# A change to a kernel

A Trainium2 kernel in raw Bass. Each change is traced through the code before it is run; then its result is given, and at the end why.

## The inputs

From the reference program:

~~~python
D_MODEL = 2048
BATCH = 1
SEQ = 256
DEPTH = 1
DEC_BATCH = 8
DEC_SEQ = 8
PAST_LEN = 2048
PAGE_SIZE = 128
MIX_WIDTH = D_MODEL // 2
RWKV_HEAD_DIM = 64
RWKV_HEADS = MIX_WIDTH // RWKV_HEAD_DIM
DECAY_RANK = 64
AAA_RANK = 64
GATE_RANK = 128
SGU_CHUNK = 128
SGU_GROUPS = 8
SGU_GROUP_DIM = MIX_WIDTH // SGU_GROUPS
XATTN_HEADS = 4
XATTN_HEAD_DIM = MIX_WIDTH // XATTN_HEADS
MEM_LEN = 256
N_BRANCH = 3
D_FF = 11 * D_MODEL // 4
CONV_WIDTH = 3
RMS_EPS = 1e-6
LN_EPS = 1e-5
GN_EPS = 64e-5
N_SHIFT = 3 * MIX_WIDTH + DECAY_RANK + AAA_RANK + GATE_RANK
N_IN = N_SHIFT + 2 * MIX_WIDTH + MIX_WIDTH + N_BRANCH * D_MODEL
kernel_name = 'rwkv7_sgu_memxattn_gated_hybrid_step'
_drawn_inputs = setup_inputs
def setup_inputs(seed: int = 0) -> dict:
    key = jax.random.key(seed)
    ks = iter(jax.random.split(key, 48))
    f32 = jnp.float32
    L, D, W, F2 = DEPTH, D_MODEL, MIX_WIDTH, 2 * D_FF
    nrm = lambda shape, s: jax.random.normal(next(ks), shape, f32) * s
    gain = lambda shape: 1.0 + nrm(shape, 0.05)
    return {
        'x_prompt': nrm((BATCH, SEQ, D), 1.0),
        'x_sample': nrm((DEC_BATCH, DEC_SEQ, D), 1.0),
        'mem_prompt': nrm((BATCH, MEM_LEN, D), 1.0),
        'state_wkv': nrm((L, DEC_BATCH, RWKV_HEADS, RWKV_HEAD_DIM, RWKV_HEAD_DIM), 0.3),
        'state_shift': nrm((L, DEC_BATCH, N_SHIFT), 1.0),
        'cache_mem_k': nrm((L, DEC_BATCH, MEM_LEN, XATTN_HEADS, XATTN_HEAD_DIM), 1.0),
        'cache_mem_v': nrm((L, DEC_BATCH, MEM_LEN, XATTN_HEADS, XATTN_HEAD_DIM), 1.0),
        'state_ffn_conv': nrm((L, DEC_BATCH, CONV_WIDTH - 1, F2), 1.0),
        'g_pre_mix': gain((L, D)),
        'w_in': nrm((L, D, N_IN), D ** -0.5),
        'mu_shift': jax.random.uniform(next(ks), (L, N_SHIFT), f32),
        'w0': jax.random.uniform(next(ks), (L, W), f32, -5.0, -0.5),
        'w_decay': nrm((L, DECAY_RANK, W), DECAY_RANK ** -0.5),
        'a0': nrm((L, W), 0.5),
        'w_aaa': nrm((L, AAA_RANK, W), AAA_RANK ** -0.5),
        'w_gate': nrm((L, GATE_RANK, W), GATE_RANK ** -0.5),
        'k_k': 0.85 + nrm((L, W), 0.05),
        'k_a': gain((L, W)),
        'r_k': nrm((L, RWKV_HEADS, RWKV_HEAD_DIM), 0.1),
        'lnx_w': gain((L, W)),
        'lnx_b': nrm((L, W), 0.02),
        'sgu_g': gain((L, W)),
        'sgu_b': nrm((L, W), 0.02),
        'w_s': nrm((L, SGU_GROUPS, SGU_CHUNK, SGU_CHUNK), SGU_CHUNK ** -0.5),
        'b_s': 1.0 + nrm((L, SGU_GROUPS, SGU_CHUNK), 0.1),
        'g_mem': gain((L, D)),
        'w_mem_k': nrm((L, D, W), D ** -0.5),
        'w_mem_v': nrm((L, D, W), D ** -0.5),
        'w_branch': nrm((L, N_BRANCH, W, D), W ** -0.5),
        'w_out': nrm((L, D, D), D ** -0.5),
        'g_post_mix': gain((L, D)),
        'g_pre_ffn': gain((L, D)),
        'w_up': nrm((L, D, F2), D ** -0.5),
        'conv_w': nrm((L, CONV_WIDTH, F2), CONV_WIDTH ** -0.5),
        'conv_b': nrm((L, F2), 0.02),
        'w_down': nrm((L, D_FF, D), D_FF ** -0.5),
        'g_post_ffn': gain((L, D)),
    }
def setup_inputs(seed=0):
    import zlib
    import numpy as np
    out = dict(_drawn_inputs(seed))
    spreads = {}
    factors = {'lnx_b': 6.371, 'sgu_b': 2.835, 'conv_b': 3.433}
    for name, (base, spread) in spreads.items():
        noise = np.random.default_rng([zlib.crc32(name.encode()), seed]).standard_normal(out[name].shape)
        drawn = base * np.exp(spread * noise) if base else spread * noise
        out[name] = __import__('jax').numpy.asarray(drawn.astype(out[name].dtype))
    for name, factor in factors.items():
        out[name] = (out[name] * factor).astype(out[name].dtype)
    return out
~~~

## The kernel

This version passes the check below. Parts that the changes do not touch are left out, as marked.

~~~python
from contextlib import ExitStack, contextmanager
import concourse.bass as bass
from concourse import mybir
F32 = mybir.dt.float32
F32R = mybir.dt.float32r
ALU = mybir.AluOpType
ACT = mybir.ActivationFunctionType
AX_X = mybir.AxisListType.X
ds = bass.ds
P = 128
D = 2048
KD = D // P
TP, NB, TB = 256, 8, 8
TS = NB * TB
T = TP + TS
# ... lines 16 to 37 left out
U_BR = [66, 90, 114]
# ... lines 39 to 48 left out
for _name, _n in PARAMS:
    COL[_name] = _at
    _at += _n // P
NPRM = _at
class Prog:
# ... lines 54 to 59 left out
    def do(self, ins, name=None):
        name = name or self.own
        ins.then_inc(self.sem(name), 1)
        self.n[name] = self.n.get(name, 0) + 1
        self.eng.wait_ge(self.sem(name), self.value(name))
    @contextmanager
    def loop(self, start, end, per):
        with self.eng.Fori(start, end) as i:
# ... lines 68 to 71 left out
            before = dict(self.n)
            yield i
            got = {m: self.n[m] - before.get(m, 0) for m in self.n if self.n[m] != before.get(m, 0)}
# ... lines 75 to 78 left out
def hybrid_step(nc, A, O):
    ctx = ExitStack()
    with ctx:
        sems = {}
        def S(name):
            if name not in sems:
                sems[name] = ctx.enter_context(nc.semaphore(name))
            return sems[name]
# ... lines 87 to 100 left out
        wk = sb("work", [P, 5120])
# ... lines 102 to 113 left out
        bank = [ctx.enter_context(nc.psum_tensor(f"bank{i}", [P, 512], F32)) for i in range(8)]
# ... lines 115 to 140 left out
        def lin(c, k, i):
            return c if not k else k * i + c
        def load_unit(sp, src, c, k=0, i=0):
            if c >= 2 or k:
                count = lin(c - 1, k, i)
                if k:
                    count = sp.to_reg(count)
                    sp.wait_ge(S("hi_done"), 1)
                sp.wait_ge(S("hi_done"), count)
                sp.wait_ge(S("lo_done"), count)
            sp.dma_start(raw[c % 2][:, :].rearrange("p (k n) -> p k n", n=src.shape[2]), src)\
              .then_inc(S(f"raw_loaded{c % 2}"), 16)
        def pe_left(eng, c, k, i, parts_k):
            if c >= NS or k:
                eng.wait_ge(S("parts"), lin(parts_of(c - NS), parts_k, i))
        def hi_unit(act, c, k=0, i=0, pk=None):
            if c >= U_END:
                return
# ... lines 159 to 168 stand in the diff
        def bank_free(pe, t, k=0, i=0):
            if t >= 4:
                pe.wait_ge(S(f"tile_out{t % 4}"), lin(t // 4, k // 4, i))
        def three(pe, out, a_hi, a_lo, b_hi, b_lo, first, last):
            pe.matmul(out, a_hi, b_hi, start=first, stop=False)
            pe.matmul(out, a_hi, b_lo, start=False, stop=False)
            return pe.matmul(out, a_lo, b_hi, start=False, stop=last)
        def pe_group_steps(pe, u, t, xh, xl, units, uk=0, tk=0, i=0, chunks=None):
            for h in range(units):
                pe.wait_ge(S("hi_done"), lin(u + h + 1, uk, i))
                s = (u + h) % NS
                for c in range(2):
                    if h == 0:
                        bank_free(pe, t + c, tk, i)
                    out = bank[(t + c) % 4][:, 0:T]
                    for k in range(8):
# ... lines 185 to 191 left out
                    if c == 0:
                        pe.wait_ge(S("lo_done"), lin(u + h + 1, uk, i))
# ... lines 194 to 203 left out
        def tile_ready(eng, u, pk=0, i=0, part=2):
            eng.wait_ge(S("parts"), lin(parts_of(u) if part == 2 else parts_of(u) - 2 + part, pk, i))
# ... lines 206 to 306 left out
        def mem_hi_part(act, aa, k):
            act.wait_ge(S("mem_g"), k + 1)
            aa.do(act.activation(ah[:, 2 * k:2 * k + 2, 0:MEM], memg(k), ACT.Copy), "mem_hi")
        def entry_act(act, aa):
            act.wait_ge(S("gm_ps"), 1)
            aa.do(act.activation(gm, bank[7][:, 496:512], ACT.Copy), "gm_ready")
# ... lines 313 to 329 left out
        def entry_dve(dve, vv):
# ... lines 331 to 335 left out
            lo_unit(dve, 0)
# ... lines 337 to 340 left out
            lo_unit(dve, 1)
# ... lines 342 to 370 left out
        def parameters_act(act, aa):
            act.wait_ge(S("entry_ps"), 10)
            aa.do(act.activation(prm[:, 0:512], bank[4][:, :], ACT.Copy))
            aa.do(act.activation(prm[:, 512:NPRM], bank[5][:, 0:NPRM - 512], ACT.Copy))
            aa.do(act.activation(zz[:, 1400:1608], bank[5][:, 128:336], ACT.Copy), "prm_ready")
# ... lines 376 to 385 left out
        def mem_pe(pe):
            for u in range(16):
# ... lines 388 to 398 left out
                for tt in range(2):
                    t = 2 * g + tt
                    if u % 4 == 0:
                        bank_free(pe, t)
                    if tt and u < 2:
                        mem_turned(pe, 2 + 4 * u)
                        mem_turned(pe, 3 + 4 * u)
                    if tt and u == 6:
                        parameters_pe(pe)
                    r = slice(128 * tt, 128 * tt + 128)
                    for k in range(4):
                        kk = 4 * (u % 4) + k
                        if u < 4 and tt == 0 and k % 2 == 0:
# ... lines 412 to 415 left out
                    if tt == 0:
                        pe.wait_ge(S("lo_done"), u + 1)
# ... lines 418 to 425 left out
        def xn_hi_part(act, aa, c):
            act.wait_ge(S("x_g"), 4 * c + 4)
            tile_ready(act, 12 + c)
            aa.do(act.activation(ah[:, 4 * c:4 * c + 4, :], mix[:, 4 * c:4 * c + 4, :], ACT.Copy), "xn_hi")
# ... lines 430 to 433 left out
        def mem_act(act, aa):
            for u in range(16):
# ... lines 436 to 452 left out
                if u % 4 == 3:
                    for t in range(2 * (u // 4), 2 * (u // 4) + 2):
# ... lines 455 to 459 left out
                        act.activation(mkv_stage[t % 4], bank[t % 4][:, :], ACT.Copy, scale=rs[:, t % 2:t % 2 + 1])\
# ... lines 461 to 469 left out
        def mem_dve(dve, vv):
# ... lines 471 to 473 left out
            for u in range(16):
# ... lines 475 to 479 left out
                lo_unit(dve, u + 2)
# ... lines 481 to 503 left out
        def mem_pool(pool):
            for t in range(8):
                pool.wait_ge(S(f"tile_out{t % 4}"), t // 4 + 1)
                g, tt = t // 2, t % 2
                dst = O["mem_k"] if g < 2 else O["mem_v"]
                pool.dma_start(dst[128 * tt:128 * tt + 128, 512 * (g % 2):512 * (g % 2) + 512], mkv_stage[t % 4])\
# ... lines 510 to 514 left out
        ATT_P = [(f"ps{n}", f"pp{n}", f"po{n}") for n in range(8)]
# ... lines 516 to 528 left out
        for n in range(8):
            ORDER_RW += ([f"ps{n + 1}"] if n < 7 else []) + [f"pp{n}", f"po{n}"]
        ORDER_RW += ["wz", "wq"]
        AT_STEP, _n = {}, 0
        for name in ORDER_RW:
            _n += STEPS_RW.get(name, 0)
            AT_STEP[name] = _n
        ALL_W = 8 * UNITS_W
        assert AT_STEP["kt0"] >= 66 and _n <= ALL_W, (AT_STEP, ALL_W)
        class Beside:
# ... lines 539 to 546 left out
            def before(self, name):
                self.due(AT_STEP[name])
        def beside_act(act):
            def unit(n):
                hi_unit(act, U_W + n + 2)
            def group(g):
                for c in range(2):
                    b = (T_W + 2 * g + c) % 4
                    tile_ready(act, U_W + 2 * g + 1, part=c + 1)
                    if g < 4:
                        act.activation(q[:, 2 * g + c, 0:T], bank[b][:, 0:T], ACT.Copy).then_inc(S(f"tile_out{b}"), 1)
# ... lines 558 to 561 left out
                    act.activation(rw[:, k, 0:TP], bank[b][:, 0:TP], ACT.Copy, scale=keep_mu[:, k:k + 1])
                    act.activation(s8[:, :, 1:TB], p8[:, :, 1:TB], ACT.Copy, scale=keep_mu[:, k:k + 1])
                    act.activation(last_t.rearrange("p (s k) -> p s k", s=NB + 1)[:, :, k],
                                   bank[b][:, TP - 1:T].rearrange("p (s t) -> p s t", t=1)[:, 0:65:8, 0], ACT.Copy)\
                       .then_inc(S("rw_part"), 1)
            return Beside(1, unit, group)
        def beside_dve(dve):
            def unit(n):
                lo_unit(dve, U_W + n + 2)
# ... lines 571 to 585 left out
        s0t = qr[:, 896:1408].rearrange("p (b v) -> p b v", b=NB)
# ... lines 587 to 593 left out
        v_, alp, be, ka, rh, t_x, t_ad, t_bd, t_bo, t_rt, t_bk, ka_t, t_ck, bon = [wslot(n) for n in range(2, 16)]
# ... lines 595 to 598 left out
        y_, ym, ysq = t_x, zc[:, 0:T], zc[:, T:2 * T]
        cum, ldx, pt = be, ka, t_bk
        rk = t_bo
        kkv, av = rw[:, 24, 0:T], rw[:, 25, 0:T]
        sq = qr[:, 2316:2636]
        wlr = qr[:, 640:896]
        pend_p, pend_s = qr[:, 2176:2180], qr[:, 2180:2188]
        sp_out = qr[0:64, 2188:2316]
        s_out = zz[0:64, 640:1664]
        s0raw = zz[64:128, 640:1664]
        RING = (4, 5, 7)
        PR = {}
        for _n in ["bonus", "ABt", "ABs", "beCt", "beCs", "A2", "B2", "BCt", "BCs", "RT1", "B4", "vkt", "vks", "RT2", "s0t",
                   "Q", "QT", "Z0", "Z0s", "Q2", "QT2", "XB", "Z1", "QT4", "alT", "Z2", "z", "za", "ssq", "Z3", "X4", "St", "Ss",
                   "S1", "X1", "S2", "S4", "S3", "X", "g", "mean", "trp", "var", "tr0", "tr1"]:
            PR[_n] = len(PR)
# ... lines 615 to 628 stand in the diff
            pool.dma_start(O["shift_s"][0:102, :], sh_stage[KSH:128, 0:128]).then_inc(S("shift_stored"), 16)
            pool.dma_start(O["shift_s"][102:208, :], sh_stage[0:106, 128:256]).then_inc(S("shift_stored"), 16)
        def wkv_pool(pool, pp):
            def load_low(j):
                n = slice(128 * j, 128 * j + 128)
                pool.dma_start(wlr[0:64, 0:128], A["w_decay"][:, n]).then_inc(S("pair_in"), 16)
                pool.dma_start(wlr[64:128, 0:128], A["w_aaa"][:, n]).then_inc(S("pair_in"), 16)
            def load_state(j):
                for h in range(2):
                    dst = s0raw.rearrange("v (b h k) -> v b h k", b=NB, h=2)[:, :, h, :]
                    pool.dma_start(dst, A["state_wkv"][:, 2 * j + h].rearrange("b v k -> v b k")).then_inc(S("pair_in"), 16)
            def load_gate(j):
                pool.dma_start(wlr[:, 128:256], A["w_gate"][:, 128 * j:128 * j + 128]).then_inc(S("gate_in"), 16)
            pool.wait_ge(S("at_v"), 3 * NB)
            load_state(0)
            pool.wait_ge(S("heads_lo"), 2)
            load_low(0)
            load_gate(0)
            pool.wait_ge(S("at_ps"), at_base(NB) + 24 - 3)
            pp.do(pool.memset(mixf, 0.0), "mix_zero")
            for j in range(KW):
                pool.wait_ge(S("wkv_ps"), PS0 + NPR * j + PR["bonus"] + 1)
                load_low(min(j + 1, KW - 1))
                pool.wait_ge(S("wkv_ps"), PS0 + NPR * j + PR["s0t"] + 1)
                load_state(min(j + 1, KW - 1))
# ... lines 654 to 659 stand in the diff
                    src = s_out.rearrange("v (b h k) -> v b h k", b=NB, h=2)[:, :, h, :]
                    pool.dma_start(O["wkv_s"][:, 2 * j + h].rearrange("b v k -> v b k"), src).then_inc(S("state_stored"), 16)
                pool.dma_start(O["wkv_p"][2 * j:2 * j + 2].rearrange("h v k -> v h k"),
                               sp_out.rearrange("v (h k) -> v h k", h=2)).then_inc(S("state_stored"), 16)
                if j + 1 < KW:
                    pool.wait_ge(S("wkv_ps"), PS0 + NPR * (j + 1))
                    load_gate(j + 1)
                if j == 3:
                    pool.wait_ge(S("parts"), parts_of(U_BR[1] - 1))
                    for n, dst in enumerate((bh, bl)):
                        pool.dma_start(dst[:, :, :].rearrange("p k t -> p (k t)"), A["sgu_parts"][n]).then_inc(S("sgu_back"), 16)
        def row_(tile):
            return rw[:, slice(tile, tile + 1) if isinstance(tile, int) else ds(tile, 1), 0:T].rearrange("p k t -> p (k t)")
        def prepare_kk(dve, vv, j):
            vv.do(dve.tensor_scalar(kkv, row_(j + 8), pcol("k_k", j), None, ALU.mult))
            vv.do(dve.tensor_tensor(sq, kkv, kkv, ALU.mult), "kk_sq")
# ... lines 676 to 679 left out
        def prepare_shifted(dve, vv, j):
            vv.do(dve.tensor_tensor(ldx, cum, ldx, ALU.subtract), "logs")
            vv.do(dve.tensor_scalar(av, av, 0.5, 0.5, ALU.mult, ALU.add))
        def prepare_k(dve, vv, j, first=False):
            tmp = t_bd if first else row_(j + 15)
            vv.do(dve.tensor_scalar(tmp, av, -1.0, pcol("k_a", j), ALU.add, ALU.mult))
            vv.do(dve.scalar_tensor_tensor(out=row_(j + 8), in0=tmp, scalar=1.0, in1=row_(j + 8), op0=ALU.add, op1=ALU.mult))
# ... lines 687 to 695 left out
        def prepare_ops(dve, vv, j):
            vv.do(dve.tensor_tensor(ka, row_(j + 8), cum, ALU.mult))
            vv.do(dve.tensor_tensor(be, av, cum, ALU.mult))
            vv.do(dve.tensor_tensor(rh, row_(j), pt, ALU.mult), "ops_ready")
        def prepare_rest(dve, vv, j):
            vv.do(dve.scalar_tensor_tensor(out=rk, in0=row_(j), scalar=pcol("r_k", j), in1=row_(j + 8), op0=ALU.mult,
                                           op1=ALU.mult), "rk_ready")
# ... lines 703 to 705 left out
        def wkv_start_dve(dve, vv, beside):
# ... lines 707 to 711 left out
            vv.do(dve.memset(st_[0], 0.0), "ring_out")
            vv.do(dve.memset(st_[1], 0.0), "gated_out")
            for c in range(2):
                vv.do(dve.memset(gs[:, c, :], 0.0), "gate_free")
            beside.before("wq")
            dve.wait_ge(S("wkv_ps"), 3)
            vv.do(dve.tensor_scalar(sq, pbank("ssq")[:, 0:T], 1e-24, None, ALU.max), "ring_out")
# ... lines 719 to 724 left out
            prepare_al(dve, vv, 0)
            beside.due(AT_STEP["wq"] + 20)
            prepare_ops(dve, vv, 0)
            prepare_rest(dve, vv, 0)
            beside.due(10 ** 6)
            for t in range(4):
                dve.wait_ge(S(f"tile_out{t}"), 14 if t >= 2 else 15)
            dve.wait_ge(S("mix_zero"), 1)
        STEPS = {"bonus": 8, "A2": 3, "RT1": 3, "RT2": 3, "Q": 3, "XB": 3, "alT": 4, "Z3": 4, "S1": 3, "S2": 3, "S3": 3,
                 "g": 5, "mean": 2, "var": 1}
        HELD = {"alT": 4, "g": 3}
        STEPS = {PR[_n]: v for _n, v in STEPS.items()}
        assert sum(STEPS.values()) == 48, sum(STEPS.values())
        UNIT_END = [next(p for p in range(NPR) if sum(STEPS.get(x, 0) for x in range(p + 1)) >= 8 * (j + 1)) for j in range(6)]
        def wkv_dve(dve, vv, n):
# ... lines 740 to 746 stand in the diff
                    dve.wait_ge(S("wkv_ps"), PS0 + NPR * i + PR[name] + 1)
                def tt(o, a, b, op, sem=None):
                    vv.do(dve.tensor_tensor(o, a, b, op), sem)
                def plain(o, name, n=T):
                    ps(name)
                    vv.do(dve.tensor_copy(o[:, 0:n], pbank(name)[:, 0:n]), "ring_out")
                def plus(o, name, n=T):
                    ps(name)
                    tt(o[:, 0:n], o[:, 0:n], pbank(name)[:, 0:n], ALU.add, "ring_out")
                def c3(ap):
                    return ap.rearrange("p (c t) -> p c t", t=CH)
                def part(o, name, at, chunks, m, sem=None):
# ... lines 759 to 766 stand in the diff
                    part(t_ad, name, 0, cs, m_ad)
                    part(t_bd, name, k, cs, m_bd)
                    part(t_bo, name, k, states, m_bo, "ring_out")
                for name, cs in (("beCt", TURNED), ("beCs", UPRIGHT)):
                    k = 64 * len(cs)
                    ps(name)
                    vv.do(dve.tensor_copy(zc3[:, cs[0]:cs[-1] + 1, 0:64], c3(pbank(name)[:, 0:k])))
                    tt(zc3[:, cs[0]:cs[-1] + 1, 64:128], c3(pbank(name)[:, k:2 * k]), m_in[:, cs[0]:cs[-1] + 1, :], ALU.mult, "ring_out")
                tt(c5(t_rt), c5(t_ad), bmid(m_id[:, :], NC), ALU.add)
                plain(t_a2, "A2")
                plain(t_b2, "B2")
                for name, cs in (("BCt", TURNED), ("BCs", UPRIGHT)):
                    ps(name)
                    part(t_bk, name, 0, cs, m_st)
                    part(t_ck, name, 64 * len(cs), cs, m_in, "ring_out")
                weights_low(0)
# ... lines 783 to 788 stand in the diff
                plain(zc, "Z0", 512)
                ps("Z0s")
                vv.do(dve.tensor_copy(zc[:, 512:640], pbank("Z0s")[:, 0:128]), "ring_out")
                weights_low(1)
                plain(t_ad, "Q2", TP)
                plain(t_bd, "QT2", TP)
                plain(t_x, "XB")
                plus(zc, "Z1", 512)
                plain(t_rt, "QT4", TP)
                plus(zc, "Z2", 512)
                weights_low(2)
                ps("ssq")
                vv.do(dve.tensor_scalar(sq, pbank("ssq")[:, 0:T], 1e-24, None, ALU.max), "ring_out")
                plus(zc, "Z3", 512)
                ps("X4")
                tt(t_x[:, TP:T], t_x[:, TP:T], pbank("X4")[:, 0:64], ALU.add, "ring_out")
                prepare_logs(dve, vv, i + 1)
                ps("St")
                tt(c3(st_all[:, 0:128]), c3(pbank("St")[:, 0:128]), bc(pend_p[:, 0:2], CH), ALU.mult)
                tt(step_[:, 0:64], pbank("St")[:, 128:192], m_id[:, :], ALU.add, "ring_out")
                ps("Ss")
                tt(c3(st_all[:, 128:256]), c3(pbank("Ss")[:, 0:128]), bc(pend_p[:, 2:4], CH), ALU.mult)
                tt(c3(step_[:, 64:192]), c3(pbank("Ss")[:, 128:256]), bmid(m_id[:, :], 2), ALU.add, "ring_out")
                prepare_shifted(dve, vv, i + 1)
                dve.wait_ge(S("turned_out"), OUT0_A + N_OUT_A * i + OUT_A["s0t"] + 1)
                tt(sam, bmid(t_x[:, TP:T], NB), bc(m_e8[:, :], HD), ALU.mult)
                tt(vtm, bmid(v_t[:, TP:T], NB), bc(m_e8[:, :], HD), ALU.mult, "sam_ready")
                def state(c):
                    ps(f"S{c}")
                    vv.do(dve.scalar_tensor_tensor(out=st_[c], in0=pbank(f"S{c}")[:, 0:64], scalar=pend_p[:, c:c + 1],
                                                   in1=st_[c], op0=ALU.mult, op1=ALU.add), "ring_out")
                state(1)
                ps("X1")
                tt(t_x[:, 64:128], t_x[:, 64:128], pbank("X1")[:, 0:64], ALU.add, "ring_out")
# ... lines 823 to 829 stand in the diff
                state(3)
                ps("X")
# ... lines 832 to 838 stand in the diff
                prepare_rest(dve, vv, i + 1)
                branch(1, 0)
                ps("g")
                vv.do(dve.scalar_tensor_tensor(out=bon, in0=bon, scalar=pcol("lnx_b", i), in1=bank[6][:, 0:T],
                                               op0=ALU.add, op1=ALU.mult))
                ps("mean")
                vv.do(dve.scalar_tensor_tensor(out=ym, in0=pbank("mean")[:, 0:T], scalar=-1.0 / HD, in1=y_,
                                               op0=ALU.mult, op1=ALU.add), "ring_out")
                tt(ysq, ym, ym, ALU.mult, "ym_sq")
                ps("trp")
                dve.wait_ge(S("state_free"), i + 1)
                vv.do(dve.tensor_copy(sp_out, pbank("trp")[0:64, 0:128]), "ring_out")
                vv.do(dve.scalar_tensor_tensor(out=ym, in0=ym, scalar=pcol("lnx_w", i), in1=bank[6][:, 0:T],
                                               op0=ALU.mult, op1=ALU.mult))
                ps("var")
                vv.do(dve.tensor_scalar(ysq, pbank("var")[:, 0:T], 1.0 / HD, GN_EPS, ALU.mult, ALU.add), "ring_out")
                prepare_ops(dve, vv, i + 1)
                branch(1, 1)
                dve.wait_ge(S("gn_sqrt"), i + 1)
# ... lines 858 to 867 stand in the diff
            aa.do(act.activation(sh_stage[:, 0:128], bank[4][:, 0:128], ACT.Copy), "shift_stage")
            aa.do(act.activation(sh_stage[0:106, 128:256], bank[4][0:106, 128:256], ACT.Copy), "shift_stage")
        def prepare_act(act, aa, j, ps=None, beside=None):
            if beside:
# ... lines 872 to 877 stand in the diff
                    aa.do(act.activation(v_t[:, c:c + k], o[:, 0:k], ACT.Copy))
                    aa.do(act.activation(ka_t[:, c:c + k], o[:, k:2 * k], ACT.Copy), "turned_out")
                for name, dst, n in (("s0t", qr[:, 896:1408], 512), ("alT", alp_t, 192)):
                    ps(name)
                    aa.do(act.activation(dst[:, 0:n], pbank(name)[:, 0:n], ACT.Copy), "turned_out")
                ps("z")
            else:
                act.wait_ge(S("wkv_ps"), 1)
            aa.do(act.activation(ldx, pbank("z")[:, 0:T], ACT.Tanh, scale=0.5,
                                 bias=half_b[:, ds(j, 1) if ps else slice(0, 1)]), "low_out")
            if ps:
                ps("za")
            else:
                act.wait_ge(S("wkv_ps"), 2)
            aa.do(act.activation(av, pbank("za")[:, 0:T], ACT.Tanh, scale=0.5,
                                 bias=half_b[:, ds(j + 8, 1) if ps else slice(8, 9)]), "low_out")
            act.wait_ge(S("logs"), j + 1)
# ... lines 895 to 899 left out
            if ps:
                act.wait_ge(S("ring_out"), OUT0 + N_OUT * (j - 1) + OUT["ssq"] + 1)
            else:
                act.wait_ge(S("ring_out"), 2)
# ... lines 904 to 906 left out
            if ps:
                ps("mean")
                act.wait_ge(S("ring_out"), OUT0 + N_OUT * j)
                aa.do(act.activation(ysq, ysq, ACT.Sqrt), "gn_sqrt")
                for m in range(2):
                    ps(f"tr{m}")
                    aa.do(act.activation(s_out[:, 512 * m:512 * m + 512], pbank(f"tr{m}")[0:64, :], ACT.Copy), "turned_out")
            else:
                aa.do(act.activation(v_, row_(j + 16), ACT.Copy), "turned_out")
            act.wait_ge(S("ops_ready"), j + 1)
            aa.do(act.activation(v_, row_(j + 16), ACT.Copy), "v_copied")
        def wkv_act(act, aa, n):
            with aa.loop(4 * n, 4 * n + 4, {"act": 2, "low_out": 2, "exps": 3, "kk_root": 1, "v_copied": 1, "gn_sqrt": 1, "turned_out": N_OUT_A}) as i:
# ... lines 920 to 924 left out
                def ps(name):
                    stream(PR[name])
                    act.wait_ge(S("wkv_ps"), PS0 + NPR * i + PR[name] + 1)
                prepare_act(act, aa, i + 1, ps)
# ... lines 929 to 932 left out
        def wkv_start_pe(pe, steps):
# ... lines 934 to 939 left out
            for h, name in enumerate(("z", "za")):
                r = slice(64 * h, 64 * h + 64)
                pe.matmul(pbank(name)[:, 0:T], wlr[r, 0:128], wa_in[r, :], start=True, stop=True).then_inc(S("wkv_ps"), 1)
            products(STEPS_RW["wq"])
            pe.wait_ge(S("kk_sq"), 1)
            pe.matmul(pbank("ssq")[:, 0:T], blk[:, :], sq, start=True, stop=True).then_inc(S("wkv_ps"), 1)
            products(ALL_W)
            pe.wait_ge(S("low_out"), 2)
        def wkv_pe(pe, n):
            u, t = U_BR[n], T_BR[n]
            for i in range(4 * n, 4 * n + 4):
# ... lines 951 to 953 left out
                        cu, ct = u - 24 * n + 3 * g, t - 32 * n + 4 * g
                        yield from pe_group_steps(pe, cu, ct, ah, al_, 2, 6, 8, i)
                        if n == 0:
                            pe.wait_ge(S("heads_lo"), 4)
                        else:
                            pe.wait_ge(S("sgu_back"), 32)
                        yield from pe_group_steps(pe, cu + 2, ct + 2, bh, bl, 1, 6, 8, i)
                steps = stream()
                def wait(name, value):
                    pe.wait_ge(S(name), value)
                def begin(name, *needs, ahead=0):
                    p = PR[name]
                    assert p == done[0] + ahead, name
                    for _ in range(STEPS.get(p, 0) - HELD.get(name, 0)):
                        next(steps, None)
                    if p < 3:
# ... lines 970 to 978 stand in the diff
                        else:
                            need.append(before)
                    by_dve, by_act = [OUT[m] for m in need if m in OUT], [OUT_A[m] for m in need if m in OUT_A]
                    if by_dve:
                        wait("ring_out", OUT0 + N_OUT * i + 1 + max(by_dve))
                    if by_act:
                        wait("turned_out", OUT0_A + N_OUT_A * i + 1 + max(by_act))
                    return pbank(name)
                def end(ins):
                    ins.then_inc(S("wkv_ps"), 1)
                    done[0] += 1
                def heads(out, pairs, start=True, stop=True, **kw):
                    for m, (a, b) in enumerate(pairs):
                        for h in range(2):
                            r = slice(64 * h, 64 * h + 64)
# ... lines 994 to 1013 left out
                def both(turned, upright, a1, b1, a2, b2):
                    t, s = begin(turned), begin(upright, ahead=1)
                    if turned == "ABt":
                        wait("ops_ready", i + 1)
# ... lines 1018 to 1040 left out
                o = begin("bonus")
                wait("rk_ready", i + 1)
                end(pe.matmul(o[:, 0:T], blk[:, :], rk, start=True, stop=True))
                both("ABt", "ABs", alp, be, be, alp)
                both("beCt", "beCs", be, None, be, rh)
# ... lines 1046 to 1050 left out
                o_t, o = begin("vkt"), begin("vks", ahead=1)
# ... lines 1052 to 1064 left out
                o = begin("s0t")
# ... lines 1066 to 1077 left out
                o = begin("alT")
                into_chunk(ch(o, 1), ch(alp, 2), m_id, 2)
                into_chunk(ch(o, 2), ch(alp, 3), m_id, 3).then_inc(S("al_upright"), 1)
                for _ in range(HELD["alT"]):
# ... lines 1082 to 1091 left out
                wait("kk_sq", i + 2)
                end(pe.matmul(o[:, 0:T], blk[:, :], sq, start=True, stop=True))
                apply("Z3", t_rt, range(NCK), "Z2")
                o = begin("X4", "s0t")
                end(heads(o[:, 0:64], [(alm[:, b, :], s0t[:, b, :]) for b in range(NB)]))
                o_t, o = begin("St", "Z3"), begin("Ss", ahead=1)
                wait("turned_out", OUT0_A + N_OUT_A * i + 1 + OUT_A["alT"])
# ... lines 1099 to 1127 left out
                wait("gated_out", i + 1)
# ... lines 1129 to 1142 left out
                wait("ring_out", OUT0 + N_OUT * i + 1 + OUT["X"])
# ... lines 1144 to 1148 left out
                for b in range(NB):
                    w = slice(TP + 8 * b, TP + 8 * b + 8)
                    last = heads(bank[6][:, w], [(s0t[:, b, :], rh[:, w])], start=False, stop=b == NB - 1, skip_group_check=True)
# ... lines 1152 to 1202 left out
        def guv_dve(dve, vv):
            vv.do(dve.memset(q[:, :, T:XT_], 0.0), "q_pad")
            with dve.Fori(0, 2) as i:
                for h in range(4):
                    lo_unit(dve, U_GUQ + 2 + h, 4, i)
# ... lines 1208 to 1210 left out
            for u in range(U_GUQ + 8, U_GUQ + 12):
                lo_unit(dve, u + 2)
# ... lines 1213 to 1215 left out
            for u in range(U_GUQ + 12, U_GUQ + 16):
# ... lines 1217 to 1219 left out
                lo_unit(dve, u + 2)
# ... lines 1221 to 1241 left out
        def sgu_dve(dve, vv, beside):
            for t in range(4):
                dve.wait_ge(S(f"tile_out{t}"), T_W // 4)
            beside.before("g1")
# ... lines 1246 to 1251 left out
            beside.before("rep")
# ... lines 1253 to 1262 left out
            for g in range(8):
                beside.before(f"gate{g}")
# ... lines 1265 to 1270 left out
        def sgu_act(act, aa, beside):
# ... lines 1272 to 1275 left out
            beside.before("g1")
# ... lines 1277 to 1279 left out
            aa.do(act.activation(bs_row[:, :, TP:T].rearrange("o g (b t) -> o g b t", b=NB),
                                 bs_row[:, :, 0:64].rearrange("o g (b t) -> o g b t", b=NB)[:, :, 0:1, :].broadcast_to([1, 8, NB, 8]),
                                 ACT.Copy), "bs_samples")
            for f in range(6):
                beside.before(f"vt{f}")
                act.wait_ge(S("sgu_ps"), 6 + f)
                m = TS if f >= 4 else P
                aa.do(act.activation(vtok[0:m, f // 2, 512 * (f % 2):512 * (f % 2) + 512], bank[4 + f % 4][0:m, :], ACT.Copy), "vt_out")
            beside.before("gate7")
            act.wait_ge(S("gated"), 8)
            aa.do(act.activation(bh[:, :, :], gu, ACT.Copy), "bh_ready")
# ... lines 1291 to 1387 left out
        def attn_dve(dve, vv, beside):
            def queries(b):
                vv.do(dve.tensor_copy(qb, q[:, :, TP + 8 * b:TP + 8 * b + 32]), "qb")
            beside.before("kt0")
# ... lines 1392 to 1394 left out
            for b in range(NB):
                base = at_base(b)
                beside.before(f"sc{b}")
# ... lines 1398 to 1401 left out
                beside.before(f"pt{b}")
                dve.wait_ge(S("at_ps"), base + 4)
                vv.do(dve.tensor_copy(pr_t, bank[5][:, 0:MEM]), "at_v")
                beside.before(f"oo{b}")
                dve.wait_ge(S("at_ps"), base + 7)
                vv.do(dve.tensor_copy(o_tok, bank[7][:, 0:MEM]), "at_v")
                beside.before(f"ot{b}")
# ... lines 1409 to 1412 left out
            beside.before("ps0")
            softmax_max(dve, vv, NB, base + 1)
            for n in range(8):
# ... lines 1416 to 1418 left out
                beside.before(f"pp{n}")
# ... lines 1420 to 1423 left out
                beside.before(f"po{n}")
# ... lines 1425 to 1432 left out
        def attn_act(act, aa, beside):
            def kts(b, f):
                act.wait_ge(S("at_ps"), at_base(b - 1) + KT_PS[f] if b else f + 1)
                aa.do(act.activation(kts_[b % 2][:, 2 * f:2 * f + 2, :], bank[KT_BANK[f]][:, :].rearrange("p (d m) -> p d m", d=2),
                                     ACT.Copy), "kt_out")
# ... lines 1438 to 1441 left out
            beside.before("kt0")
            for f in range(4):
                kts(0, f)
            for b in range(NB):
                beside.before(f"sc{b}")
                exps(b)
                beside.before(f"ka{b}")
                kts(b + 1, 0)
                kts(b + 1, 1)
                beside.before(f"kb{b}")
                kts(b + 1, 2)
                kts(b + 1, 3)
            for n in range(8):
                beside.before(f"pp{n - 1}" if n else "ps0")
                exps(NB + n)
                if n >= 2 and n % 2 == 0:
                    beside.before(f"po{n - 1}")
# ... lines 1459 to 1461 left out
            beside.before("wz")
            split_heads_act(act, aa, 3)
        def attn_pe(pe, steps):
# ... lines 1465 to 1534 left out
            def scores(n):
                h, t = n // 2, n % 2
                products(f"ps{n}")
# ... lines 1538 to 1561 left out
        def split_heads_act(act, aa, h):
            act.wait_ge(S("at_v"), 3 * NB + 4 * h + 4)
            act.wait_ge(S("sgu_away"), 32)
            aa.do(act.activation(bh[:, 2 * h:2 * h + 2, :], q[:, 2 * h:2 * h + 2, 0:T], ACT.Copy), "heads_hi")
# ... lines 1566 to 1569 left out
        def low_act(act, aa):
# ... lines 1571 to 1574 left out
            aa.do(act.activation(wa_in[64:128, :], rw[64:128, 24, 0:T], ACT.Copy), "sig_g")
            aa.do(act.activation(sg, rw[:, 25, 0:T], ACT.Tanh, scale=0.5), "sig_g")
        def branch_act_unit(act, j, i):
            hi_unit(act, U_BR[0] + j + 2, 6, i)
            if j % 3 == 1:
                for c in range(2):
                    t = T_BR[0] + 4 * (j // 3) + c
                    tile_ready(act, U_BR[0] + j, 12, i, c + 1)
                    act.wait_ge(S("gate_free"), 4 * i + 2 * (j // 3) + c + 1)
                    act.activation(gs[:, c, :], bank[t % 4][:, 0:T], ACT.Tanh, scale=0.5).then_inc(S(f"tile_out{t % 4}"), 1)
        def add_branch(dve, vv, n, g, c, i):
# ... lines 1586 to 1588 left out
            tile_ready(dve, U_BR[0] + 3 * g + 2, 12, i, c + 1)
# ... lines 1590 to 1595 left out
        def branch_pe(pe):
            with pe.Fori(8, 12) as i:
                for g in range(2):
                    pe_group(pe, U_BR[0] + 3 * g, T_BR[0] + 4 * g, ah, al_, 2, 6, 8, i)
                    pe.wait_ge(S("bl_ready"), 2)
                    pe_group(pe, U_BR[0] + 3 * g + 2, T_BR[0] + 4 * g + 2, bh, bl, 1, 6, 8, i)
        def branch_act(act, aa):
            tile_ready(act, U_BR[2] - 1)
            act.wait_ge(S("gated_out"), KW + 1)
            aa.do(act.activation(bh[:, :, :], rw[:, 0:KW, 0:T], ACT.Copy), "bh_ready")
# ... lines 1606 to 1608 left out
            for j in range(5):
                branch_act_unit(act, j, 11)
            tile_ready(act, U_OUT - 2)
            for c in range(3):
                out_hi_part(act, aa, c)
            branch_act_unit(act, 5, 11)
        def out_hi_part(act, aa, c):
            act.wait_ge(S("gate_free"), 38 + 4 * c)
            aa.do(act.activation(ah[:, 4 * c:4 * c + 4, :], mix[:, 4 * c:4 * c + 4, :], ACT.Copy, scale=0.5), "mx_hi")
        def out_lo_part(dve, vv, c):
            dve.wait_ge(S("mx_hi"), c + 1)
            vv.do(dve.scalar_tensor_tensor(out=al_[:, 4 * c:4 * c + 4, :], in0=mix[:, 4 * c:4 * c + 4, :], scalar=0.5,
                                           in1=ah[:, 4 * c:4 * c + 4, :], op0=ALU.mult, op1=ALU.subtract), "mx_lo")
        def branch_dve(dve, vv):
            dve.wait_ge(S("bh_ready"), 2)
            vv.do(dve.tensor_tensor(bl[:, :, :], rw[:, 0:KW, 0:T], bh[:, :, :], ALU.subtract), "bl_ready")
# ... lines 1625 to 1631 stand in the diff
                lo_unit(dve, U_BR[0] + 2 + h, 6, 11)
            for c in range(2):
                add_branch(dve, vv, 2, 0, c, 11)
            for h in range(2):
                lo_unit(dve, U_BR[0] + 5 + h, 6, 11)
            out_lo_part(dve, vv, 0)
            out_lo_part(dve, vv, 1)
            for c in range(2):
                add_branch(dve, vv, 2, 1, c, 11)
            lo_unit(dve, U_BR[0] + 7, 6, 11)
            out_lo_part(dve, vv, 2)
            out_lo_part(dve, vv, 3)
        mo = wk[:, 0:5120].rearrange("p (k t) -> p k t", k=KD)
        red, rstd = zz[:, 640:960], zz[:, 960:1280]
        def square_act(act, n, src, k=0, i=0):
            act.wait_ge(S("squares_added"), lin(n + (3 if n >= KD else 1), k, i))
            act.activation(gs[:, n % 2, :], src, ACT.Square).then_inc(S("tile_squares"), 1)
        def add_squares_dve(dve, n, k=0, i=0):
            dve.wait_ge(S("tile_squares"), lin(n + 1, k, i))
            dve.wait_ge(S("squares_added"), lin(n + (4 if n >= KD else 2), k, i))
            dve.tensor_tensor(red, red, gs[:, n % 2, :], ALU.add).then_inc(S("squares_added"), 1)
        def start_squares_dve(dve, before):
            for n in range(2):
                dve.memset(red, 0.0).then_inc(S("squares_added"), 1)
                dve.wait_ge(S("squares_added"), before + n + 1)
# ... lines 1657 to 1660 left out
        def out_act(act, aa):
# ... lines 1662 to 1664 left out
            with act.Fori(0, 4) as i:
                for g in range(2):
                    hi_unit(act, U_OUT + 2 * g + 2, 4, i)
                    for c in range(2):
# ... lines 1669 to 1671 left out
                        act.activation(mo[:, ds(4 * i + 2 * g + c, 1), :].rearrange("p k t -> p (k t)"),
                                       bank[t % 4][:, 0:T], ACT.Copy, scale=prm[:, ds(4 * i + COL["g_post_mix"] + 2 * g + c, 1)])\
                           .then_inc(S(f"tile_out{t % 4}"), 1)
                    hi_unit(act, U_OUT + 2 * g + 3, 4, i)
        def out_dve(dve, vv):
# ... lines 1677 to 1679 left out
            with dve.Fori(0, 3) as i:
                for g in range(2):
                    lo_unit(dve, U_OUT + 2 + 2 * g, 4, i)
                    for c in range(2):
                        add_squares_dve(dve, 2 * g + c, 4, i)
                    lo_unit(dve, U_OUT + 3 + 2 * g, 4, i)
            for g in range(2):
                lo_unit(dve, U_OUT + 14 + 2 * g)
                for c in range(2):
                    add_squares_dve(dve, 12 + 2 * g + c)
                if g == 0:
                    lo_unit(dve, U_OUT + 15)
# ... lines 1692 to 1725 left out
        def res_act(act, aa):
# ... lines 1727 to 1731 left out
            aa.do(act.activation(bank[1][:, 0:T], rstd, ACT.Copy), "r_copied")
# ... lines 1733 to 1736 left out
            for c in range(8):
                act.wait_ge(S("hn"), 2 * (c + 1))
                aa.do(act.activation(ah[:, 2 * c:2 * c + 2, :], mo[:, 2 * c:2 * c + 2, :], ACT.Copy), "hn_hi")
            for f in range(3):
                act.wait_ge(S("cst_ps"), f + 1)
                w = 512 if f < 2 else 384
                aa.do(act.activation(rwr[:, 5552 + 512 * f:5552 + 512 * f + w], bank[4 + f][:, 0:w], ACT.Copy), "cst_out")
        def res_dve(dve, vv):
# ... lines 1745 to 1759 left out
            for c in range(8):
# ... lines 1761 to 1765 left out
                if c == 4:
                    lo_unit(dve, U_FFN + 1)
# ... lines 1768 to 1798 left out
        def first_up_pe(pe, u, t):
            for c in range(2):
                bank_free(pe, t + c)
            for h in range(2):
# ... lines 1803 to 1811 left out
                pe.wait_ge(S("lo_done"), u + h + 1)
# ... lines 1813 to 1823 left out
        def down_tile_pe(pe, u, tt, g, c4, at=0, k=0, i=0):
            if c4 == 0:
                pe.wait_ge(S("lo_done"), lin(u + g + 1, 12 if k else 0, i))
            s = (u + g) % NS
            bank_free(pe, tt, 24 if k else 0, i)
            for kk in range(4):
                o = 512 * kk + 128 * c4
                last = three(pe, bank[tt % 4][:, 0:T], hi[s][:, o:o + P], lo[s][:, o:o + P],
                             bh[:, at + kk, :], bl[:, at + kk, :], kk == 0, kk == 3)
            last.then_inc(S("parts"), 1)
        def down_pe(pe, u, t, k=0, i=0, c=0):
            pe.wait_ge(S("ff_lo"), lin(c, 2 if k else 0, i))
# ... lines 1836 to 1838 left out
        U_LAST, T_LAST = U_FFN + 8 + 12 * (NCH - 2), T_FFN + 8 + 24 * (NCH - 2)
# ... lines 1840 to 1905 left out
        def ffn_act(act, aa):
            def rows(u, t, q, g, k=0, i=0):
                tk, pk = (24, 32) if k else (0, 0)
                for c in range(2):
                    l, b = 2 * g + c, (t + c) % 4
                    if q >= 4:
                        act.wait_ge(S("ext_free"), lin(q + c - 3, 8 if k else 0, i))
                    tile_ready(act, u, pk, i, c + 1)
                    act.activation(ext[:, l, 2:2 + TP], bank[b][:, 0:TP], ACT.Copy)
                    act.activation(smp_c(ext)[:, l, :, 2:2 + TB], bank[b][:, TP:T].rearrange("p (b t) -> p b t", b=NB),
                                   ACT.Copy).then_inc(S(f"tile_out{b}"), 1)
# ... lines 1917 to 1922 left out
            def split(turn, at=0):
                act.wait_ge(S("ff"), turn + 1)
                aa.do(act.activation(bh[:, at:at + 4, 0:TP], cval[:, :, 0:TP], ACT.Copy), "ff_hi")
                aa.do(act.activation(bh[:, at:at + 4, TP:T].rearrange("p k (b t) -> p k b t", b=NB), smp_c(cval)[:, :, :, 0:TB], ACT.Copy),
# ... lines 1927 to 1965 left out
            for n in range(16):
                if n < 6:
                    for m in (2 * n, 2 * n + 1):
                        c, k = m // 3, m % 3
                        act.wait_ge(S("h_ps"), m + 1)
                        aa.do(act.activation(y_stage[k][:, 512 * c:512 * c + 512], bank[4 + m % 3][0:token_rows(k), :], ACT.Copy),
                              "h_turned")
                elif 8 <= n < 12:
                    f = n - 8
                    act.wait_ge(S("lo_done"), U_END - 1)
                    act.wait_ge(S("tail_ps"), f + 1)
                    w = 512 if f < 3 else 128
                    aa.do(act.activation(tail_stage[:, 512 * f:512 * f + w], bank[4 + (12 + f) % 3][:, 0:w], ACT.Copy), "tail_out")
                tt = T_LAST + 24 + n
                act.wait_ge(S(f"tile_out{tt % 4}"), tt // 4 + 1)
# ... lines 1981 to 1983 left out
        def ffn_dve(dve, vv):
            def conv(t, q, k=0, i=0):
                l, half = q % 4, q // 4 % 2
                dst = cval if half else cgate
                dve.wait_ge(S(f"tile_out{t % 4}"), lin(t // 4 + 1, 6 if k else 0, i))
# ... lines 1989 to 2012 left out
            def lo(u, k=0, i=0):
                lo_unit(dve, u + 2, 12 if k else 0, i, 32 if k else 0)
            def down_tile(u, t, g, c, k=0, i=0):
                tt = t + 4 * g + c
                b = tt % 4
                dve.wait_ge(S("parts"), lin(parts_of(u + g) - 3 + c, 32 if k else 0, i))
                f = facc[:, 4 * g + c, :]
                dve.tensor_tensor(f, f, bank[b][:, 0:T], ALU.add).then_inc(S(f"tile_out{b}"), 1)
                dve.wait_ge(S(f"tile_out{b}"), lin(tt // 4 + 1, 6 if k else 0, i))
# ... lines 2022 to 2147 left out
        def _(sp):
# ... lines 2149 to 2164 left out
            for n, b in enumerate((2, 1, 0)):
                with sp.Fori(0, 4) as i:
                    for g in range(2):
                        for h in range(2):
                            load_unit(sp, kv(A["w_in"], 8 * h, 512 * i + NSH + 3 * W + D * b + 256 * g), U_BR[n] + 3 * g + h, 6, i)
                        load_unit(sp, kv(A["w_branch"][b], 0, 512 * i + 256 * g), U_BR[n] + 3 * g + 2, 6, i)
# ... lines 2171 to 2174 left out
            def up(half, c, k, i, chunk=0):
                for g in range(2):
                    for h in range(2):
                        n0 = half * DFF + 256 * g + 512 * (1 if k else chunk)
                        load_unit(sp, kv(A["w_up"], 8 * h, lin(n0, 512 if k else 0, i)), c + 2 * g + h, 12 if k else 0, i)
# ... lines 2180 to 2277 left out
~~~

## The check

Each version is built for the chip and then run in the instruction-level simulator with its race detector on. The run must end, and the outputs must be finite and agree with the reference within bounds. A version can fail by a data race, a semaphore race, a deadlock, NaN or inf, wrong values, a read of memory that it has not written, or a refusal by the build. The simulator fills memory that was never written with NaN and refuses most reads of bytes that still belong to an earlier tile.

## Change 1, to the kernel above

~~~diff
--- before.py
+++ after.py
@@ -159,10 +159,12 @@
             act.wait_ge(S(f"raw_loaded{c % 2}"), lin(16 * (c // 2 + 1), 8 * k, i))
             pe_left(act, c, k, i, 2 * k if pk is None else pk)
             act.activation(hi[c % NS][:, :], raw[c % 2][:, :], ACT.Copy).then_inc(S("hi_done"), 1)
-        def lo_unit(dve, c, k=0, i=0, pk=None):
+        def lo_unit(dve, c, k=0, i=0, pk=None, in_turn=False):
             if c >= U_END:
                 return
             dve.wait_ge(S("hi_done"), lin(c + 1, k, i))
+            if in_turn:
+                dve.wait_ge(S("lo_done"), lin(c, k, i))
             pe_left(dve, c, k, i, 2 * k if pk is None else pk)
             dve.tensor_tensor(lo[c % NS][:, :], raw[c % 2][:, :], hi[c % NS][:, :], ALU.subtract)\
                .then_inc(S("lo_done"), 1)
@@ -615,14 +617,14 @@
         NPR = len(PR)
         OUT, OUT_A = {}, {}
         for _n in PR:
-            if _n in ("vkt", "vks", "s0t", "alT", "tr0", "tr1"):
+            if _n in ("bonus", "vkt", "vks", "s0t", "alT", "tr0", "tr1"):
                 OUT_A[_n] = len(OUT_A)
             elif _n not in ("z", "za", "g"):
                 OUT[_n] = len(OUT)
         N_OUT, N_OUT_A = len(OUT), len(OUT_A)
         PS0, OUT0, OUT0_A = 3, 2, 1
         def pbank(name):
-            return bank[6] if name == "g" else bank[RING[PR[name] % 3]]
+            return bank[6] if name in ("g", "beCs") else bank[RING[PR[name] % 3]]
         def shift_pool(pool):
             pool.wait_ge(S("shift_stage"), 2)
             pool.dma_start(O["shift_p"], sh_stage[0:KSH, 0:128]).then_inc(S("shift_stored"), 16)
@@ -654,6 +656,8 @@
                 if j:
                     pool.wait_ge(S("state_stored"), 48 * j)
                 pp.do(pool.memset(rwr[:, KSH * T + 250:KSH * T + 251], 0.0), "state_free")
+                for h in (3, 4, 5):
+                    lo_unit(pool, U_BR[j // 4] - 24 * (j // 4) + h + 2, 6, j, in_turn=True)
                 pool.wait_ge(S("turned_out"), OUT0_A + N_OUT_A * (j + 1))
                 pool.wait_ge(S("ring_out"), OUT0 + N_OUT * j + OUT["trp"] + 1)
                 for h in range(2):
@@ -740,7 +744,7 @@
             u = U_BR[n]
             with vv.loop(4 * n, 4 * n + 4, PER_V) as i:
                 def weights_low(j):
-                    lo_unit(dve, u - 24 * n + j + 2, 6, i)
+                    lo_unit(dve, u - 24 * n + j + 2, 6, i, in_turn=j == 0)
                 def branch(g, c):
                     add_branch(dve, vv, n, g, c, i)
                 def ps(name):
@@ -759,8 +763,6 @@
                     k = len(chunks)
                     m = m[:, chunks[0]:chunks[0] + k, :] if len(m.shape) == 3 else bmid(m[:, :], k)
                     tt(c5(o)[:, chunks[0]:chunks[0] + k], c3(pbank(name)[:, at:at + 64 * k]), m, ALU.mult, sem)
-                ps("bonus")
-                tt(bon, pbank("bonus")[:, 0:T], row_(i + 16), ALU.mult, "ring_out")
                 for name, cs in (("ABt", TURNED), ("ABs", UPRIGHT)):
                     k, states = 64 * len(cs), tuple(c for c in cs if c < NCK)
                     ps(name)
@@ -783,6 +785,8 @@
                 plus(t_rt, "RT1")
                 plain(t_bd, "B4")
                 plus(t_rt, "RT2")
+                dve.wait_ge(S("turned_out"), OUT0_A + N_OUT_A * i + OUT_A["bonus"] + 1)
+                tt(bon, bon, row_(i + 16), ALU.mult)
                 prepare_kk(dve, vv, i + 1)
                 plain(t_a2, "Q", TP)
                 plain(t_b2, "QT", TP)
@@ -823,7 +827,6 @@
                 prepare_k(dve, vv, i + 1)
                 state(2)
                 branch(0, 0)
-                weights_low(3)
                 ps("S4")
                 tt(sam, pbank("S4")[:, :].rearrange("p (b v) -> p b v", b=NB), s0t, ALU.add)
                 tt(sam, sam, bc(pend_s, HD), ALU.mult, "ring_out")
@@ -832,7 +835,6 @@
                 tt(t_x[:, 128:TP], t_x[:, 128:TP], pbank("X")[:, 0:128], ALU.add, "ring_out")
                 branch(0, 1)
                 prepare_norm(dve, vv, i + 1)
-                weights_low(4)
                 prepare_al(dve, vv, i + 1)
                 dve.wait_ge(S("y_ps"), i + 1)
                 vv.do(dve.tensor_copy(y_, bank[6][:, 0:T]), "y_out")
@@ -858,10 +860,9 @@
                 vv.do(dve.reciprocal(ysq, ysq))
                 tt(ym, ym, ysq, ALU.mult)
                 tt(row_(i), ym, bon, ALU.add, "gated_out")
-                weights_low(5)
         def bmid(ap, n):
             return ap.rearrange("p (o t) -> p o t", o=1).broadcast_to([ap.shape[0], n, ap.shape[1]])
-        PER_V = {"dve": 32, "kk_sq": 1, "logs": 1, "ring_out": N_OUT, "rk_ready": 1, "ops_ready": 1,
+        PER_V = {"dve": 33, "kk_sq": 1, "logs": 1, "ring_out": N_OUT, "rk_ready": 1, "ops_ready": 1,
                  "sam_ready": 1, "y_out": 1, "ym_sq": 1, "gated_out": 1, "gate_free": 4}
         def shift_act(act, aa):
             act.wait_ge(S("last_ps"), 1)
@@ -872,6 +873,8 @@
                 beside.before("wq")
             if ps:
                 i = j - 1
+                ps("bonus")
+                aa.do(act.activation(bon, pbank("bonus")[:, 0:T], ACT.Copy), "turned_out")
                 for name, c, k in (("vkt", 0, 128), ("vks", 128, 192)):
                     ps(name)
                     o = pbank(name)
@@ -970,9 +973,9 @@
                         wait("ring_out", OUT0 + N_OUT * i)
                         wait("turned_out", OUT0_A + N_OUT_A * i)
                     need = list(needs)
-                    if p >= 3 and name != "g":
+                    if p >= 3 and name not in ("g", "beCs"):
                         before = list(PR)[p - 3]
-                        if before == "g":
+                        if before in ("g", "beCs"):
                             before = list(PR)[p - 6]
                         if before in ("z", "za"):
                             wait("low_out", 2 * i + 3 + (before == "za"))
@@ -1625,7 +1628,7 @@
             with vv.loop(8, 11, {"gate_free": 4}) as i:
                 for g in range(2):
                     for h in range(3):
-                        lo_unit(dve, U_BR[0] + 3 * g + 2 + h, 6, i)
+                        lo_unit(dve, U_BR[0] + 3 * g + 2 + h, 6, i, in_turn=g + h == 0)
                     for c in range(2):
                         add_branch(dve, vv, 2, g, c, i)
             for h in range(3):
~~~

### Trace

1. The hunks, in order.
 - `lo_unit` gains `in_turn`, an extra wait on `lo_done` at c. It touches `raw`, `hi`, `lo`.
 - "bonus" moves from `OUT` to `OUT_A`, so `N_OUT` falls by 1 and `N_OUT_A` rises to 7. `pbank("beCs")` becomes bank 6.
 - The pool loop gains three `lo_unit` calls, h = 3, 4, 5.
 - DVE `weights_low(0)` gets `in_turn`.
 - DVE no longer drains the bonus bank.
 - DVE multiplies `bon` by `row_(i + 16)` after RT2, behind a `turned_out` wait.
 - `weights_low(3)`, `(4)` and `(5)` leave DVE; `PER_V["dve"]` goes to 33.
 - `prepare_act` copies the bonus bank into `bon`.
 - PE `begin` treats beCs like g.
 - `branch_dve` puts `in_turn` on its first unit.

2. Do two engines incrementing `lo_done` race? U_BR[n] - 24n is 66 for n = 0 and n = 1. In trip j, DVE makes units 66+6j+2, +3, +4 and the pool makes +5, +6, +7.
 - Trip 0: DVE waits `lo_done` >= 68 and makes 68, 69, 70. The pool waits 71, 72, 73 and makes 71, 72, 73.
 - Trip 1: DVE waits 74, which is exactly the count after unit 73.
 - Trip 7: the pool ends with unit 115. `branch_dve` at i = 8 waits 68+48 = 116.

 Each handover is a wait for the full earlier count, and units 2 and 3 of a DVE run follow its first in the FIFO. This closes.

3. Are the pool's operands protected? The pool waits `hi_done` at c+1, which follows the raw load. `pe_left` waits for PE to leave the `lo` slot. The raw reload waits `lo_done` at its own index minus one, so the pool's read is over. The `hi` slot is rewritten only after such a reload. All operands are in SBUF, where a GpSimd `tensor_tensor` is possible. The dtypes of `hi` and `lo` are declared in lines left out.

4. Can the pool's new waits form a cycle? In trip j the `state_free` memset comes before the three units, so DVE's wait at "trp" does not depend on them. Unit +5 needs DVE's unit +4, issued before "ssq". Going by c - NS, the last unit needs PE parts from this trip's own stream, whose last `STEPS` entry is "var". PE consumes +6 and +7 only in the next trip. The state store still waits for tr1 and trp, which do not depend on the store of the same trip. The loads of the next gate and low weights are only delayed. No cycle appears in the printed lines.

5. Counts. Before trip 0, `ring_out` is 2 (one memset, one `sq`) and `turned_out` is 1, matching OUT0 and OUT0_A. In a trip, ACT increments `turned_out` for bonus, vkt, vks, s0t, alT, tr0 and tr1: seven, in dictionary order. DVE's `tt(bon, bon, row_(i + 16), ALU.mult)` has no name, so "dve" rises by one, to 33, and `ring_out` loses one. These agree.

6. Bank 6 for beCs. PR gives bonus 0, ABt 1, ABs 2, beCt 3, beCs 4, A2 5, B2 6, BCt 7. BCt has beCs three places back, so `begin` uses place 1, ABt, whose bank is RING[1], the same as BCt's. beCt waits for bonus through `turned_out`, the new list.

 beCs itself waits for no earlier occupant. Bank 6 is last read in the preceding trip by the `lnx_w` instruction on DVE. That stands before `ring_out` for "var", and PE waited for `OUT0 + N_OUT * i` at p < 3. Later y writes into bank 6 follow PE waits on `ring_out` far beyond beCs. The bank closes for trips after the first; what used bank 6 before trip 0 is partly left out.

7. Now `bon`. The writer in trip i is `aa.do(act.activation(bon, pbank("bonus")[:, 0:T], ACT.Copy), "turned_out")`. The same-trip readers are safe: DVE waits `turned_out` for bonus before the multiply, then uses `bon` in its own order, with `vv.do` waiting after each use. The last reader of a trip is `tt(row_(i), ym, bon, ALU.add, "gated_out")`, DVE's final instruction. Formerly DVE also made the next write to `bon`, so its own wait in `vv.do` after the read covered this. Is ACT's write of trip i+1 ordered after that read of trip i?

8. ACT's side, i = 0 to i = 1. ACT waits `ring_out` at `OUT0 + N_OUT * j` with j = 1 ("var" done), issues `gn_sqrt`, drains tr0 and tr1, waits `ops_ready` at 2, copies `v_`, and starts trip 1 with `ps("bonus")`. DVE's side after "var" is `prepare_ops(dve, vv, i + 1)`, `branch(1, 1)`, the wait on `gn_sqrt`, `reciprocal`, `tt(ym, ym, ysq, ALU.mult)`, then the read of `bon`. `ops_ready` is raised before `branch(1, 1)`, so it does not order that read. `gn_sqrt` runs the other way: it releases DVE.

9. Does PE's bonus product carry the order? For p < 3 PE waits `ring_out` at OUT0 + N_OUT*1 and `turned_out` at OUT0_A + 7; both can be met before the read. `wait("rk_ready", i + 1)` is met by `prepare_rest(dve, vv, i + 1)`, which stands before "g". The printed `wait("gated_out", i + 1)` comes after St and Ss. With the initial memset giving 1, in trip 1 it does wait for trip 0's `gated_out`, but only after bonus has been sent.

10. Could the eight branch steps ahead of bonus carry it? They need `lo_done` for unit 72, made by the pool, and the matching `hi_done`. `bank_free` asks for `tile_out` of the gate tiles of the preceding group, raised by ACT's Tanh. None of these increments follows DVE's `gated_out`. The first Tanh of the new trip belongs to unit j = 1, whose `UNIT_END` lies after bonus. Its `gate_free` could at most reach `branch(1, 1)`, still ahead of the `bon` read. The ACT `stream` body (lines 920 to 924) is left out, but the printed waits give no edge.

11. So ACT's write of `bon` for trip i+1 and DVE's read of `bon` at the end of trip i are unordered in SBUF. The Trainium skill's architecture page says that engines run in parallel and synchronise only through semaphores, so nothing else orders them. This occurs at each handover of trips 0 to 7. The last trip has no later bonus.

12. Forecast: the lo split, the counts and the bank 6 move hold on the printed lines. The fault met first is the missing order from `gated_out` to ACT's bonus copy, a write-after-read race on `bon`. A race detector would report it even when timing leaves the values right.

Verdict before the run: it fails with a data race (chance of passing: 12 in 100).

### Result

The version failed with a data race.

~~~text
RaceCondition: Single-core race (core 0)
WRITE(work) without proper synchronization with prior op READ(work) which is DVE instruction #458, but this WRITE is only synchronized with DVE instructions through #453.
Prior Instruction I-4762 : DVE TensorTensor out=[dt.float32@rw_set:R[DVE_tmp_4767][[8576, 128], [1, 320]]] in=[dt.float32@work_set:[[5120, 128], [1, 320]], dt.float32@work_set+4800:[[5120, 128], [1, 320]]] op=AluOpType.add  update:S[gated_out]++1
Current Instruction I-2090 : ACT Activation wait:S[wkv_ps]>=R[Activation_tmp_2087] out=[dt.float32@work_set+4800:[[5120, 128], [1, 320]]] in=[dt.float32@bank4_set:[[512, 128], [1, 320]], 0, 1, 0] func=ActivationFunctionType.Copy  update:S[turned_out]++1
~~~

## Trying a fix

Steps 7 to 11 found this. In the message, `work_set+4800` is `bon`; the prior read is DVE instruction #458, `tt(row_(i), ym, bon, ALU.add, "gated_out")`, and ACT's bonus copy is ordered only through DVE #453. ACT needs `gated_out` at `i + 1` before the copy: one memset plus i finished trips.

~~~diff
--- before.py
+++ after.py
@@ -875,4 +875,5 @@
                 i = j - 1
                 ps("bonus")
+                act.wait_ge(S("gated_out"), i + 1)
                 aa.do(act.activation(bon, pbank("bonus")[:, 0:T], ACT.Copy), "turned_out")
                 for name, c, k in (("vkt", 0, 128), ("vks", 128, 192)):
~~~

The wait puts every earlier trip's last read of `bon` before the copy; trip 0 is met by the memset. No count changes. The tail of the DVE trip needs `gn_sqrt` and gate tiles, which ACT has raised before this wait, so no cycle is seen. What remains is a fault hidden behind the first: the pool's handovers of `lo_done`, or bank 6 before trip 0, where lines are left out. Passing is likely. Chance of passing: 84 in 100.

The patched version passed the check.

The run confirms that this wait orders the copy after the read; the patched version was not run on a chip. The patch cures the fault and gives up the overlap of ACT's bonus copy, and of ACT's work behind it, with the end of DVE's preceding trip. Ahead of PE's bonus product the same wait should also serve, by the printed lines, but would hold PE before that product too; that was not run. That ACT has by then raised the gate tiles rests on the left-out `stream` body.

## Why change 1 failed

The deciding rule is the Trainium skill's (architecture page): engines run in parallel and only semaphores order them. In the first kernel DVE itself wrote `bon` in the next trip, with `vv.do` waiting after each of its instructions. A chip would be exposed too: an early copy would give the add the next trip's bonus. Whether timing would ever let it through there is not run.

The trace in hindsight. Step 7 asked the deciding question about `bon`, and steps 8 to 10 tested the waits that might have ordered ACT's copy; steps 7 to 9 hold on the printed lines.

Step 10's claim that the eight steps before bonus need `lo_done` for unit 72 rests on the place of the yield in left-out lines, and its end on the left-out `stream` body; the result confirms that no edge came from there. Step 11's "each handover of trips 0 to 7" includes the change of loop between trips 3 and 4, whose surroundings are left out, and one message does not show each.

The patched version keeps the `lo_done` handover, the new counts and beCs in bank 6, and its pass bears out steps 2 to 6 in the simulator.

To carry over. When the write of a buffer reused every loop trip moves to another engine, look for a wait that orders the new writer after the old engine's last read in the preceding trip, as well as for the wait from write to read within a trip.
